# A change to a kernel

A Trainium2 kernel in Tile. Each change is traced through the code before it is run; then its result is given, and at the end why.

## The inputs

From the reference program:

~~~python
D_MODEL = 1024
BATCH = 1
SEQ = 256
DEPTH = 1
CHUNK = 64
GMLP_BLOCK = 128
GMLP_GROUPS = 4
GMLP_WIDTH = D_MODEL
GMLP_GROUP_DIM = GMLP_WIDTH // GMLP_GROUPS
SB_HEADS = 16
SB_HEAD_DIM = 64
SB_WIDTH = SB_HEADS * SB_HEAD_DIM
SB_QBLOCK = 128
D_FF = 2816
N_BRANCHES = 2
D_IN = 2 * GMLP_WIDTH + 3 * SB_WIDTH + N_BRANCHES * D_MODEL
EPS = 1e-6
DEPTH_2 = 2
N_HEADS = 16
HEAD_DIM = D_MODEL // N_HEADS
D_FF_2 = 4 * D_MODEL
N_A_LAYERS = DEPTH_2 // 2
N_B_LAYERS = DEPTH_2 - N_A_LAYERS
MOBA_BLOCK = 256
MOBA_TOPK = 3
MOBA_Q_CHUNK = 16
FOX_Q_BLOCK = 128
RMS_EPS = 1e-6
NEG_INF = -1e30
_drawn_inputs = setup_inputs
def setup_inputs(seed=0):
    out = dict(first_inputs(seed))
    for name, value in second_inputs(seed + 1).items():
        if name != "x":
            out[name + "_2"] = value
    return out
def setup_inputs(seed=0):
    import zlib
    import numpy as np
    out = dict(_drawn_inputs(seed))
    spreads = {}
    factors = {'b_gate': 5.164,
     'gmlp_ln_g': 4.17,
     'gmlp_ln_b': 3.738,
     'ff2_norm': 2.975,
     'attn_norm_2': 8.0,
     'kv_norm_2': 8.0,
     'mlp_norm_2': 3.553,
     'final_norm_2': 2.854}
    for name, (base, spread) in spreads.items():
        noise = np.random.default_rng([zlib.crc32(name.encode()), seed]).standard_normal(out[name].shape)
        drawn = base * np.exp(spread * noise) if base else spread * noise
        out[name] = __import__('jax').numpy.asarray(drawn.astype(out[name].dtype))
    for name, factor in factors.items():
        out[name] = (out[name] * factor).astype(out[name].dtype)
    return out
~~~

## The kernel

This version passes the check below. Parts that the changes do not touch are left out, as marked.

~~~python
from contextlib import ExitStack
import concourse.bass as bass
import concourse.tile as tile
from concourse import mybir
from concourse._compat import with_exitstack
F32 = mybir.dt.float32
F32R = mybir.dt.float32r
BF = mybir.dt.bfloat16
I32 = mybir.dt.int32
AF = mybir.ActivationFunctionType
OP = mybir.AluOpType
AX = mybir.AxisListType
D = 1024
T = 256
DFF = 2816
# ... lines 16 to 24 stand in the diff
        self.tok, self.stagger = tok, stagger
        self.width = sum(c for _, _, c in srcs)
        self.banks = self.width // 256
        self.kph = 1024 // self.width
        self.ps = None
# ... lines 30 to 36 left out
    w_f_2, b_f_2, mlp_norm_2, w_up_2, w_down_2, final_norm_2,
    out,
):
    nc = tc.nc
    V, S, PE = nc.vector, nc.scalar, nc.tensor
    consts = ctx.enter_context(tc.tile_pool(name="consts", bufs=1))
    raws = ctx.enter_context(tc.tile_pool(name="raws", bufs=RAW))
    whis = ctx.enter_context(tc.tile_pool(name="whis", bufs=RING))
    wlos = ctx.enter_context(tc.tile_pool(name="wlos", bufs=RING))
    big = ctx.enter_context(tc.tile_pool(name="big", bufs=1))
    tmps = ctx.enter_context(tc.tile_pool(name="tmps", bufs=9))
    smalls = ctx.enter_context(tc.tile_pool(name="smalls", bufs=4))
    psum = ctx.enter_context(tc.tile_pool(name="psum", bufs=4, space=bass.MemoryType.PSUM))
    ctx.enter_context(tc.manual_schedule())
    def slot(i, shape, dt=F32, name="slot"):
        return big.tile(shape, dt, name=f"{name}{i}", tag=f"s{i}")
    def temp(dt=F32, name="tmp"):
        return tmps.tile([128, 768], dt, name=name, tag="tmp")
    def bank(ring):
        return psum.tile([128, 512], F32, name=f"ps{ring}", tag=f"ps{ring}")
    def raw32(ap):
        return ap.bitcast(F32)
    def v2(ap):
# ... lines 60 to 117 stand in the diff
            g.ps = [bank(g.ring) for _ in range(g.banks)]
            g.started = [False] * g.banks
        seq = [(h, kl) for h in hs for kl in range(g.kph)]
        def mm(b, dst, lhsT, rhs, stop):
# ... lines 122 to 128 stand in the diff
                col = kl * g.width + nt * 128
                wh, wl = hi_t[h][:, col:col + 128], lo_t[h][:, col:col + 128]
                xh, xl = g.xin(k, nt)
                dst = g.ps[b][:, j * T:(j + 1) * T]
                mm(b, dst, wh, xh, False)
# ... lines 134 to 140 stand in the diff
            xh, xl = xh[:, tok * 128:(tok + 1) * 128], xl[:, tok * 128:(tok + 1) * 128]
            for ch in range(nch):
                col = kl * g.width + ch * 512
                b = tok * nch + ch
                mm(b, g.ps[b], xh, hi_t[h][:, col:col + 512], False)
                mm(b, g.ps[b], xh, lo_t[h][:, col:col + 512], False)
            for ch in range(nch):
                col = kl * g.width + ch * 512
                b = tok * nch + ch
                mm(b, g.ps[b], xl, hi_t[h][:, col:col + 512], last)
        fn, n = (tsm, 2) if g.tok else (ws, g.banks)
# ... lines 152 to 161 left out
    ident = consts.tile([128, 128], F32)
    V.tensor_scalar(ident, jp, 0.0, None, op0=OP.is_equal)
    x_in = slot(0, [128, 2, D], name="xin")
    gains = consts.tile([128, 128], F32)
    V.memset(gains, 0.0)
    def rows(ap, r, n):
        S.dma_start(gains[r:r + n, :], bass.AP(tensor=ap.tensor, offset=ap.offset, ap=[[128, n], [1, 128]]))
    for t in range(2):
        for hf in range(2):
            (nc.sync if hf == 0 else S).dma_start(
                x_in[:, t, hf * 512:(hf + 1) * 512],
                bass.AP(tensor=x.tensor, offset=x.offset + t * 128 * D + hf * 512, ap=[[D, 128], [1, 512]]))
        if t == 0:
            rows(ff1_norm, 0, 8)
    for _ in range(RAW):
        pass
    G_FF1, G_MIX, G_FF2, G_FIN, G_AT, G_KV, G_MLP, G_BG = 0, 8, 16, 24, 32, 48, 56, 72
    rows(mix_norm, G_MIX, 8)
    rows(ff2_norm, G_FF2, 8)
    rows(final_norm, G_FIN, 8)
    rows(attn_norm_2, G_AT, 16)
    rows(kv_norm_2, G_KV, 8)
    rows(mlp_norm_2, G_MLP, 16)
# ... lines 185 to 187 left out
    wf_raw = consts.tile([128, 8, 16], F32)
    bf_col = consts.tile([16, 1], F32)
    S.dma_start(w_s, bass.AP(tensor=gmlp_w_s.tensor, offset=gmlp_w_s.offset,
                             ap=[[128, 128], [128 * 128, 4], [1, 128]]))
    S.dma_start(bs_bc, bass.AP(tensor=gmlp_b_s.tensor, offset=gmlp_b_s.offset,
                               ap=[[0, 128], [128, 4], [1, 128]]))
    S.dma_start(wf_raw, bass.AP(tensor=w_f_2.tensor, offset=w_f_2.offset,
                                ap=[[16, 128], [128 * 16, 8], [1, 16]]))
    S.dma_start(bf_col, bass.AP(tensor=b_f_2.tensor, offset=b_f_2.offset, ap=[[1, 16], [1, 1]]))
    gcol = consts.tile([128, 128], F32)
    gfa = consts.tile([128, 8], F32)
    ones = consts.tile([128, 128], F32)
    V.memset(ones, 1.0)
    eps = consts.tile([128, 1], F32)
    V.memset(eps, EPS)
    one = ones[:, 0:1]
    zero = consts.tile([128, 1], F32)
    V.memset(zero, 0.0)
    xT = consts.tile([128, 8, T], F32)
# ... lines 207 to 234 left out
    def scaled(dst, src, cols, k):
        hh, hl = dst
        S.activation(hh[:, k, :], src, AF.Copy, scale=cols[:, k:k + 1])
        V.scalar_tensor_tensor(hl[:, k, :], src, cols[:, k:k + 1], raw32(hh[:, k, :]),
                               op0=OP.mult, op1=OP.subtract)
# ... lines 240 to 313 stand in the diff
    cur = {}
    def hn_in(k, nt):
        return cur["hn"][0][:, k, :], cur["hn"][1][:, k, :]
    def fixed_in(name):
        def f(k, nt):
            h, l = cur[name]
            return h[k // 8][:, k % 8, :], l[k // 8][:, k % 8, :]
        return f
    def hidden(name, his, los):
        def mk():
# ... lines 324 to 342 stand in the diff
        for i in range(6):
            c0 = 512 * i
            w = min(512, DFF - c0)
            g = add(Group(r, [(wg, c0, w), (wu, c0, w)], 8, hn_in))
            if first is None:
                first = g
                at(g.u0, hidden(name, his, los))
# ... lines 350 to 356 stand in the diff
    ff1 = ffn(A, "ffa", g1, u1, d1, (1, 2, 3), (4, 5, 6))
    def resid_to(g, alpha, bases):
        def f():
            outs = []
            cur["hn"] = hn_tiles()
            outs.append((cur["hn"], bases[0]()))
# ... lines 363 to 369 stand in the diff
    gates = [add(Group((B, A)[i], [(win, 5120 + i * D, D)], 8, hn_in)) for i in range(2)]
    norm_at(gates[0].u0, A, cols=True)
    at(gates[0].u0 + 1, late_consts)
    at(gates[0].u0 + 1, w_s_prep, A)
    lnp = {}
# ... lines 375 to 379 left out
    def gate_evac(g, i, b):
# ... lines 381 to 383 left out
        V.tensor_mul(v2(t[:, :512]), v2(g.ps[b]), bc2(R["bc"]))
        for j in range(2):
            nt = 2 * b + j
            S.activation(cur["gate", i][:, nt, :], t[:, j * T:(j + 1) * T], AF.Sigmoid,
                         bias=gcol[:, G_BG + 8 * i + nt:G_BG + 8 * i + nt + 1])
# ... lines 389 to 391 left out
    gv = add(Group(B, [(win, D, D)], 8, hn_in, tok=True))
    gu = add(Group(A, [(win, 0, D)], 8, hn_in))
    def gv_evac(b):
        if b == 0:
            cur["gv"] = slot(8, [128, 2, D], name="gv")
        t, ch = divmod(b, 2)
# ... lines 398 to 402 left out
        V.tensor_mul(v2(t[:, :512]), v2(gu.ps[b]), bc2(R["bc"]))
        S.activation(cur["u"][:, 2 * b:2 * b + 2, :], v2(t[:, :512]), AF.Gelu)
    def ln_stats():
        mv = smalls.tile([128, 8, 2], F32, name="mv", tag="mv", bufs=1)
        for i in range(8):
            t, g = divmod(i, 4)
            st = smalls.tile([128, 6], F32, name="st", tag="st", bufs=4)
            V.bn_stats(st, cur["gv"][:, t, g * 256:(g + 1) * 256])
            V.bn_aggr(mv[:, i, :], st)
        rs = smalls.tile([128, 8], F32, name="lnr", tag="lnr", bufs=1)
# ... lines 413 to 427 stand in the diff
        for j in range(2):
            ct = 2 * b + j
            for n in range(2):
                PE.matmul(p[:, (2 * j + n) * 128:(2 * j + n + 1) * 128],
                          cur["gv"][:, n, ct * 128:(ct + 1) * 128], wmT[:, b, :], start=True, stop=True)
    def spatial_evac(b):
# ... lines 434 to 436 left out
        V.tensor_add(t[:, :512].rearrange("p (a b) -> p a b", a=4),
                     cur["sp", b].rearrange("p (a b) -> p a b", a=4),
                     bs_bc[:, b, None, :].to_broadcast([128, 4, 128]))
        V.tensor_mul(v2(t[:, :512]), v2(t[:, :512]), cur["u"][:, 2 * b:2 * b + 2, :])
        split(cur["ya"][0][:, 2 * b:2 * b + 2, :], cur["ya"][1][:, 2 * b:2 * b + 2, :], v2(t[:, :512]))
# ... lines 442 to 472 stand in the diff
            at(g.u1, v_evac, g, ch, vslot)
            vs.append(g)
        vs = []
        qk(0)
        qk(1)
        vg(0)
        qk(2)
        vg(1)
        qk(3)
        return qs, vs
# ... lines 483 to 489 stand in the diff
        return us
# ... lines 491 to 497 stand in the diff
            PE.matmul(O[64 * h:64 * h + 64, 0:256], vv[:, 0, c:c + 64], w[:, h * 384:h * 384 + 256],
                      start=True, stop=False, skip_group_check=True)
        for h in range(2):
            c = (2 * p + h) * 64
# ... lines 502 to 508 stand in the diff
                rw = slice(64 * h, 64 * h + 64)
                PE.matmul(banks[h][:, c:c + n], left[i][rw, cl:cl + 128], right[j][rw, cr:cr + n],
                          start=start and i + j == 0, stop=i == 1, skip_group_check=True)
    sb = {}
    def stick_1(ring, p):
        qh, ql, kh, kl = qk_of(p)
        hb = [bank(ring), bank(ring)]
        sb[p] = hb
        scores(hb, 0, 256, (kh, kl), (qh, ql), 0, 0, True)
        scores(hb, 256, 128, (kh, kl), (qh, ql), 128, 128, False)
        a = temp(name="za")
        for h in range(2):
            PE.matmul(v2(hb[h])[:, :, 0:128], identb, maskS, start=False, stop=True, skip_group_check=True)
# ... lines 522 to 537 stand in the diff
        for h in range(2):
            o = h * 384
            for i, s in enumerate(sb[p, "s"]):
                PE.matmul(hb[h][:, :384], tri, s[:, o:o + 384], start=False, stop=False, skip_group_check=True)
            for i, s in enumerate(sb[p, "s"]):
                PE.matmul(hb[h][:, 128:256], nones, s[:, o + 256:o + 384], start=False, stop=i == 1,
# ... lines 544 to 561 stand in the diff
        V.tensor_mul(ga, ga, v2(g.ps[b]))
    for i, g in enumerate(brA):
        for b in range(2):
# ... lines 565 to 582 stand in the diff
        scores(hb, 0, 256, (qh, ql), (kh, kl), 128, 0, True)
        scores(hb, 256, 128, (qh, ql), (kh, kl), 0, 0, False)
# ... lines 585 to 592 stand in the diff
                                       accum_out=mx[:, 2 * h + j:2 * h + j + 1])
        V.tensor_scalar(mx, mx, -1.0, None, op0=OP.mult)
        sb[p, "s"] = (s, mx)
    def soft_2(p):
        s, mx = sb[p, "s"]
        sm = smalls.tile([128, 4], F32, name="sm", tag="smx", bufs=3)
        V.memset(sm, 0.0)
# ... lines 600 to 607 stand in the diff
        s = sb[p, "s"][0]
        w = temp(name="pw")
        for h in range(2):
            o = h * 384
            PE.transpose(hb[h][:, 0:128], s[:, o + 256:o + 384], ident)
            PE.transpose(hb[h][:, 128:256], s[:, o:o + 128], ident)
            PE.transpose(hb[h][:, 256:384], s[:, o + 128:o + 256], ident)
# ... lines 615 to 622 stand in the diff
    def fox_bias(h, bt):
        ncb = cur["ncb"][h // 8][:, h % 8, :]
        ct = cur["ct"]
        V.scalar_tensor_tensor(bt[:, :256], ncb, ct[:, 1, h:h + 1], maskA[:, :256], op0=OP.add, op1=OP.add)
# ... lines 627 to 637 stand in the diff
        for i in range(4):
            g = add(Group(r, [(w, D * i, D)], 8, hn_in))
            if i == 0:
                at(g.u0, hidden(name, his, los))
                norm_at(g.u0, other[r])
            def evac(g=g, i=i, b=0):
                t = temp(name="rl")
# ... lines 645 to 674 stand in the diff
            PE.matmul(p[:, :T], wf[:, 0, k, :], h, start=k == 0, stop=False, skip_group_check=True)
            PE.matmul(p[:, :T], wf[:, 0, k, :], l, start=False, stop=False, skip_group_check=True)
            PE.matmul(p[:, :T], wf[:, 1, k, :], h, start=False, stop=k == 7, skip_group_check=True)
        fx["p"] = p
# ... lines 679 to 707 stand in the diff
        ct = smalls.tile([128, 2, 16], F32, name="ct", tag="ct", bufs=1)
# ... lines 709 to 715 stand in the diff
            p = bank(B)
            for i in range(2):
                h = 2 * b + i
                for c, s in enumerate((ch, cl)):
                    PE.matmul(p[:, i * T:(i + 1) * T], sel[:, h, :], s[:, :T], start=c == 0, stop=c == 1,
                              skip_group_check=True)
            dst = cur["ncb"][b // 4][:, 2 * b % 8:2 * b % 8 + 2, :]
            if b % 2:
                V.tensor_copy(dst, v2(p))
# ... lines 725 to 738 stand in the diff
    fin = {}
    def x_back():
        fin["x"] = slot(2, [128, 2, D], name="xtok")
        fin["g"] = big.tile([128, D], F32, name="fing", tag="hnh")
        fin["sq"] = big.tile([128, D], F32, name="finsq", tag="hnl")
        S.dma_start(fin["g"], bass.AP(tensor=final_norm_2.tensor, offset=final_norm_2.offset,
                                      ap=[[0, 128], [1, D]]))
        for b in range(4):
            t, hf = divmod(b, 2)
# ... lines 748 to 752 left out
    def finish():
        for t in range(2):
            ss = smalls.tile([128, 2], F32, name="ss", tag="ss", bufs=2)
            V.memset(ss, 0.0)
            xt = fin["x"][:, t, :]
            for hf in range(2):
                xh = xt[:, hf * 512:(hf + 1) * 512]
                V.tensor_add(xh, xh, last.ps[2 * t + hf])
# ... lines 761 to 767 stand in the diff
                (nc.sync if hf else S).dma_start(
                    bass.AP(tensor=out.tensor, offset=out.offset + t * 128 * D + hf * 512,
                            ap=[[D, 128], [1, 512]]), xh)
    at(last.u1, finish)
    for _ in range(RAW):
        issue_dma()
    p = bank(B)
    PE.transpose(p[:, :128], gains, ident)
    V.tensor_copy(gcol[:, 0:8], p[:, 0:8])
    cur["hn"] = hn_tiles()
    for b in range(4):
        p = bank(A)
        for j in range(2):
            k = 2 * b + j
            for t in range(2):
                PE.transpose(p[:, j * T + t * 128:j * T + (t + 1) * 128], x_in[:, t, k * 128:(k + 1) * 128], ident)
        V.tensor_copy(xT[:, 2 * b:2 * b + 2, :], v2(p))
        for k in (2 * b, 2 * b + 1):
            scaled(cur["hn"], xT[:, k, :], gcol, k)
    def all_gains():
        p = bank(B)
        PE.transpose(p[:, :128], gains, ident)
        V.tensor_copy(gcol[:, 8:128], p[:, 8:128])
        V.tensor_mul(gfa, gcol[:, G_FIN:G_FIN + 8], gcol[:, G_AT:G_AT + 8])
# ... lines 792 to 797 stand in the diff
    for u in sorted(events):
        assert u < len(units), u
_INS = [
# ... lines 801 to 806 left out
def kernel(**inputs):
# ... lines 808 to 814 left out
    for name in _INS:
        a = _np.ascontiguousarray(inputs[name])
        arrays[f"in_{name}_dram"] = a
        args.append(nc.dram_tensor(f"in_{name}_dram", a.shape, _mybir.dt.from_np(a.dtype), kind="ExternalInput").ap())
    for i, (shape, dtype) in enumerate(_OUTS):
        dt = _mybir.dt.from_np(_np.dtype(dtype))
        args.append(nc.dram_tensor(f"out_{i}_dram", shape, dt, kind="ExternalOutput").ap())
# ... lines 822 to 826 left out
~~~

## The check

Each version is built for the chip and then run in the instruction-level simulator with its race detector on. The run must end, and the outputs must be finite and agree with the reference within bounds. A version can fail by a data race, a semaphore race, a deadlock, NaN or inf, wrong values, a read of memory that it has not written, or a refusal by the build. The simulator fills memory that was never written with NaN and refuses most reads of bytes that still belong to an earlier tile. Tile gives a tile its slot at its first write; tiles of one tag take their slots in the order in which the code first writes them, while other ready work may be reordered; a deadlock over slots is found when the kernel is built.

## Change 1, to the kernel above

~~~diff
--- before.py
+++ after.py
@@ -16,9 +16,9 @@
 DFF2 = 4096
 EPS = 1e-6
 NEG = -1e30
-RAW = 4
-RING = 4
-AHEAD = 2
+RAW = 6
+RING = 5
+AHEAD = 3
 class Group:
     def __init__(self, ring, srcs, ktiles, xin, tok=False, stagger=False):
         self.ring, self.srcs, self.ktiles, self.xin = ring, srcs, ktiles, xin
@@ -60,58 +60,52 @@
         return ap.rearrange("p (a b) -> p a b", a=2)
     def bc2(ap):
         return ap[:, None, :].to_broadcast([128, 2, T])
-    chunks, halves, units, events = [], [], [], {}
+    halves, units, events, before = [], [], {}, {}
     def at(u, fn, *a):
         events.setdefault(int(u), []).append((fn, a))
+    def pre(u, fn, *a):
+        before.setdefault(int(u), []).append((fn, a))
     def add(g):
         g.u0 = len(units)
-        kk = 2 * g.kph
-        nch = g.ktiles // kk
-        for c in range(nch):
-            chunks.append((g, c * kk, kk))
-            hs = []
-            for i in range(2):
-                hs.append(len(halves))
-                halves.append((len(chunks) - 1, i, g, c * kk + i * g.kph))
-            if g.stagger and c == nch - 1:
-                units.append((g, hs))
-            else:
-                units.extend((g, [h]) for h in hs)
+        hs = []
+        for k0 in range(0, g.ktiles, g.kph):
+            hs.append(len(halves))
+            halves.append((g, k0))
+        n = len(hs) - (2 if g.stagger else 0)
+        units.extend((g, [h]) for h in hs[:n])
+        if g.stagger:
+            units.append((g, hs[n:]))
         g.u1 = len(units) - 1
         return g
     raw_t, hi_t, lo_t = {}, {}, {}
     state = {"split": 0, "dma": 0}
     def issue_dma():
-        c = state["dma"]
-        if c >= len(chunks):
+        h = state["dma"]
+        if h >= len(halves):
             return
         state["dma"] += 1
-        g, k0, kk = chunks[c]
-        t = raws.tile([128, kk, g.width], F32, name="raw", tag="raw")
-        raw_t[c] = t
-        step = 1 if c == 0 else kk
-        for k in range(0, kk, step):
-            off = 0
-            for ap, c0, cols in g.srcs:
-                ld = ap.shape[1]
-                nc.sync.dma_start(
-                    t[:, k:k + step, off:off + cols],
-                    bass.AP(tensor=ap.tensor, offset=ap.offset + (k0 + k) * 128 * ld + c0,
-                            ap=[[ld, 128], [128 * ld, step], [1, cols]]))
-                off += cols
+        g, k0 = halves[h]
+        t = raws.tile([128, g.kph, g.width], F32, name="raw", tag="raw")
+        raw_t[h] = t
+        off = 0
+        for ap, c0, cols in g.srcs:
+            ld = ap.shape[1]
+            nc.sync.dma_start(
+                t[:, :, off:off + cols],
+                bass.AP(tensor=ap.tensor, offset=ap.offset + k0 * 128 * ld + c0,
+                        ap=[[ld, 128], [128 * ld, g.kph], [1, cols]]))
+            off += cols
     def split_to(n):
         while state["split"] <= min(n, len(halves) - 1):
             h = state["split"]
             state["split"] += 1
-            c, i, g, _ = halves[h]
-            src = raw_t[c].rearrange("p k c -> p (k c)")[:, i * 1024:(i + 1) * 1024]
+            src = raw_t.pop(h).rearrange("p k c -> p (k c)")
             hi = whis.tile([128, 1024], F32R, name="whi", tag="whi")
             lo = wlos.tile([128, 1024], F32R, name="wlo", tag="wlo")
             hi_t[h], lo_t[h] = hi, lo
             S.activation(hi, src, AF.Copy)
             V.tensor_sub(lo, src, raw32(hi))
-            if i == 1:
-                issue_dma()
+            issue_dma()
     def unit_mm(u):
         g, hs = units[u]
         if g.ps is None:
@@ -122,7 +116,7 @@
             PE.matmul(dst, lhsT, rhs, start=not g.started[b], stop=stop, skip_group_check=True)
             g.started[b] = True
         def ws(h, kl, b):
-            k = halves[h][3] + kl
+            k = halves[h][1] + kl
             last = k == g.ktiles - 1
             for j in range(2):
                 nt = 2 * b + j
@@ -134,7 +128,7 @@
                 mm(b, dst, wh, xl, False)
                 mm(b, dst, wl, xh, last and j == 1)
         def tsm(h, kl, tok):
-            k = halves[h][3] + kl
+            k = halves[h][1] + kl
             last = k == g.ktiles - 1
             nch = g.width // 512
             xh, xl = g.xin(k, 0)
@@ -240,74 +234,102 @@
     def split(hi, lo, src):
         S.activation(hi, src, AF.Copy)
         V.tensor_sub(lo, src, raw32(hi))
-    def resid(g, alpha, outs):
-        for b in range(4):
+    def resid(g, alpha, outs, banks):
+        for b in banks:
             xb = xT[:, 2 * b:2 * b + 2, :]
             V.scalar_tensor_tensor(xb, v2(g.ps[b]), alpha, xb, op0=OP.mult, op1=OP.add)
             for k in (2 * b, 2 * b + 1):
-                for dst, cols in outs:
-                    scaled(dst, xT[:, k, :], cols, k)
-    def sum_squares(acc, cols=None):
+                for (hh, _), cols in outs:
+                    S.activation(hh[:, k, :], xT[:, k, :], AF.Copy, scale=cols[:, k:k + 1])
+        for b in banks:
+            for k in (2 * b, 2 * b + 1):
+                for (hh, hl), cols in outs:
+                    V.scalar_tensor_tensor(hl[:, k, :], xT[:, k, :], cols[:, k:k + 1], raw32(hh[:, k, :]),
+                                           op0=OP.mult, op1=OP.subtract)
+    R = {}
+    def squares(cols=None):
         sq = []
         for b in range(4):
             t = temp(name="sq")
-            for j in range(2):
-                k = 2 * b + j
-                if cols is None:
-                    if j == 0:
-                        S.activation(v2(t[:, :512]), xT[:, k:k + 2, :], AF.Square)
-                else:
+            if cols is None:
+                S.activation(v2(t[:, :512]), xT[:, 2 * b:2 * b + 2, :], AF.Square)
+            else:
+                for j in range(2):
+                    k = 2 * b + j
                     S.activation(t[:, j * T:(j + 1) * T], xT[:, k, :], AF.Square, scale=cols[:, k:k + 1])
             sq.append(t[:, :512])
-            if b % 2:
-                V.tensor_add(sq[b - 1], sq[b - 1], sq[b])
+        return sq
+    def add_up(acc, sq):
+        V.tensor_add(sq[0], sq[0], sq[1])
+        V.tensor_add(sq[2], sq[2], sq[3])
         V.tensor_add(sq[0], sq[0], sq[2])
         V.tensor_add(acc, sq[0][:, :T], sq[0][:, T:])
-    def inv_sqrt(dst, src, ncol):
-        S.activation(dst, src, AF.Sqrt, bias=eps, scale=1.0 / D)
-        V.reciprocal(dst, dst)
-    R = {}
-    def norm_a(two=False):
-        R["acc"] = smalls.tile([128, 2, T], F32, name="acc", tag="acc", bufs=1)
-        sum_squares(R["acc"][:, 0, :])
+    def norm_at(u, ring, two=False, cols=False):
+        n = 512 if two else T
+        def a():
+            R["sq"] = squares()
+            R["acc"] = smalls.tile([128, 2, T], F32, name="acc", tag="acc", bufs=1)
+        def b():
+            add_up(R["acc"][:, 0, :], R["sq"])
+            if two:
+                R["sq"] = squares(gcol[:, G_FIN:G_FIN + 8])
+        def b2():
+            add_up(R["acc"][:, 1, :], R["sq"])
+        def c():
+            p = bank(ring)
+            R["p"] = p
+            PE.matmul(p[:, :n], ones, R["acc"].rearrange("p a t -> p (a t)")[:, :n], start=True, stop=True)
+            r = smalls.tile([128, T], F32, name="rstd", tag="rstd", bufs=2)
+            S.activation(r, p[:, :T], AF.Sqrt, bias=eps, scale=1.0 / D)
+            R["r"] = r
+        def d():
+            r = R["r"]
+            V.reciprocal(r, r)
+            if two:
+                r2 = smalls.tile([128, T], F32, name="rstd2", tag="rstd", bufs=2)
+                V.tensor_mul(r2, r, r)
+                V.tensor_mul(r2, r2, R["p"][:, T:])
+                S.activation(r2, r2, AF.Sqrt, bias=eps, scale=1.0 / D)
+                R["r2"] = r2
+            else:
+                e(r)
+        def d2():
+            r, r2 = R["r"], R["r2"]
+            V.reciprocal(r2, r2)
+            V.tensor_mul(r2, r2, r)
+            e(r2)
+        def d3(ks):
+            for k in ks:
+                V.scalar_tensor_tensor(xT[:, k, :], xT[:, k, :], gcol[:, G_FIN + k:G_FIN + k + 1], R["r"],
+                                       op0=OP.mult, op1=OP.mult)
+        def e(r):
+            R["bc"] = r
+            if cols:
+                rq = smalls.tile([128, T], F32, name="rq", tag="rq", bufs=1)
+                V.tensor_scalar(rq, r, 0.125, None, op0=OP.mult)
+                R["q"] = rq
+        def f():
+            r = R["bc"]
+            p = bank(ring)
+            for t in range(2):
+                PE.transpose(p[:, t * 128:(t + 1) * 128], r[:, t * 128:(t + 1) * 128], ident)
+            rc = smalls.tile([128, 2], F32, name="rcol", tag="rcol", bufs=2)
+            V.tensor_copy(rc, p[:, :T].rearrange("p (t c) -> p t c", t=2)[:, :, 0])
+            R["col"] = rc
+        at(u + 1, a)
+        at(u + 2, b)
         if two:
-            sum_squares(R["acc"][:, 1, :], gcol[:, G_FIN:G_FIN + 8])
-    def norm_b(ring, two=False, cols=False):
-        p = bank(ring)
-        n = 512 if two else T
-        PE.matmul(p[:, :n], ones, R["acc"].rearrange("p a t -> p (a t)")[:, :n], start=True, stop=True)
-        r = smalls.tile([128, T], F32, name="rstd", tag="rstd", bufs=2)
-        inv_sqrt(r, p[:, :T], T)
+            at(u + 3, b2)
+        v = u + 4 if two else u + 3
+        at(v, c)
+        at(v + 1, d)
         if two:
-            for k in range(8):
-                V.scalar_tensor_tensor(xT[:, k, :], xT[:, k, :], gcol[:, G_FIN + k:G_FIN + k + 1], r,
-                                       op0=OP.mult, op1=OP.mult)
-            r2 = smalls.tile([128, T], F32, name="rstd2", tag="rstd", bufs=2)
-            V.tensor_mul(r2, r, r)
-            V.tensor_mul(r2, r2, p[:, T:])
-            inv_sqrt(r2, r2, T)
-            V.tensor_mul(r2, r2, r)
-            r = r2
-        R["bc"] = r
+            at(v + 2, d2)
+            for i in range(4):
+                at(v + 3 + i, d3, (2 * i, 2 * i + 1))
+            v += 1
         if cols:
-            rq = smalls.tile([128, T], F32, name="rq", tag="rq", bufs=1)
-            V.tensor_scalar(rq, r, 0.125, None, op0=OP.mult)
-            R["q"] = rq
-            at(R["u"] + 1, norm_c, ring)
-    def norm_c(ring):
-        r = R["bc"]
-        p = bank(ring)
-        for t in range(2):
-            PE.transpose(p[:, t * 128:(t + 1) * 128], r[:, t * 128:(t + 1) * 128], ident)
-        rc = smalls.tile([128, 2], F32, name="rcol", tag="rcol", bufs=2)
-        V.tensor_copy(rc, p[:, :T].rearrange("p (t c) -> p t c", t=2)[:, :, 0])
-        R["col"] = rc
-    def norm_at(u, ring, two=False, cols=False):
-        def nb():
-            R["u"] = u + 2
-            norm_b(ring, two, cols)
-        at(u, norm_a, two)
-        at(u + 2, nb)
+            at(v + 2, f)
     def colsof(base, i=0):
         return gcol[:, base + 8 * i:base + 8 * i + 8]
     A, B = "A", "B"
@@ -324,19 +346,26 @@
             cur[name] = ([slot(i, [128, 8, T], F32R, name=name + "h") for i in his],
                          [slot(i, [128, 8, T], F32R, name=name + "l") for i in los])
         return mk
-    def put_hidden(name, nt, src):
+    def hid(name, nt):
         h, l = cur[name]
-        hv, lv = h[nt // 8][:, nt % 8:nt % 8 + 2, :], l[nt // 8][:, nt % 8:nt % 8 + 2, :]
-        split(hv, lv, src)
-    def swiglu_evac(g, n0, bg, bu, name):
+        return h[nt // 8][:, nt % 8:nt % 8 + 2, :], l[nt // 8][:, nt % 8:nt % 8 + 2, :]
+    def put_hidden(u, name, nt, src, fin=None):
+        hv, lv = hid(name, nt)
+        def lo():
+            V.tensor_sub(lv, src, raw32(hv))
+        S.activation(hv, src, AF.Copy)
+        pre(u + 1, lo)
+    def swiglu_evac(u, g, n0, bg, bu, name):
         r = bc2(R["bc"])
-        t, u = temp(name="gt"), temp(name="ut")
-        tv, uv = v2(t[:, :512]), v2(u[:, :512])
+        t, w = temp(name="gt"), temp(name="ut")
+        tv, uv = v2(t[:, :512]), v2(w[:, :512])
         V.tensor_mul(tv, v2(g.ps[bg]), r)
+        V.tensor_mul(uv, v2(g.ps[bu]), r)
         S.activation(tv, tv, AF.Silu)
-        V.tensor_mul(uv, v2(g.ps[bu]), r)
-        V.tensor_mul(uv, uv, tv)
-        put_hidden(name, n0, uv)
+        def b():
+            V.tensor_mul(uv, uv, tv)
+            put_hidden(u + 1, name, n0, uv)
+        pre(u + 1, b)
     def ffn(ring, name, wg, wu, wd, his, los):
         other = {A: B, B: A}
         r, first = ring, None
@@ -350,7 +379,7 @@
                 norm_at(g.u0, other[r])
             nb = g.banks // 2
             for b in range(nb):
-                at(g.u1 + b, swiglu_evac, g, 4 * i + 2 * b, b, nb + b, name)
+                at(g.u1 + b, swiglu_evac, g.u1 + b, g, 4 * i + 2 * b, b, nb + b, name)
             r = other[r]
         return add(Group(r, [(wd, 0, D)], DFF // 128, fixed_in(name), stagger=True))
     g1, u1, d1 = ff1_w_gate[0], ff1_w_up[0], ff1_w_down[0]
@@ -363,7 +392,8 @@
             if len(bases) > 1:
                 cur["hn2"] = (slot(6, [128, 8, T], F32R, name="kvh"), slot(7, [128, 8, T], F32R, name="kvl"))
                 outs.append((cur["hn2"], bases[1]()))
-            resid(g, alpha, outs)
+            resid(g, alpha, outs, (0, 1))
+            at(g.u1 + 1, resid, g, alpha, outs, (2, 3))
         at(g.u1, f)
     resid_to(ff1, 0.5, [lambda: colsof(G_MIX)])
     win = w_in[0]
@@ -413,15 +443,16 @@
         S.activation(rs, mv[:, :, 1], AF.Sqrt, bias=eps, scale=1.0)
         V.reciprocal(rs, rs)
         lnp["mv"], lnp["rs"] = mv, rs
-    def ln_apply(t):
-        for g in range(4):
+    def ln_apply(hf, t):
+        for g in (2 * hf, 2 * hf + 1):
             i = 4 * t + g
             xg = cur["gv"][:, t, g * 256:(g + 1) * 256]
             V.tensor_scalar(xg, xg, lnp["mv"][:, i, 0:1], lnp["rs"][:, i:i + 1],
                             op0=OP.subtract, op1=OP.mult)
-        xt = cur["gv"][:, t, :]
-        V.tensor_mul(xt, xt, lnp["t"][:, 0, :])
-        V.tensor_add(xt, xt, lnp["t"][:, 1, :])
+        c = slice(hf * 512, (hf + 1) * 512)
+        xt = cur["gv"][:, t, c]
+        V.tensor_mul(xt, xt, lnp["t"][:, 0, c])
+        V.tensor_add(xt, xt, lnp["t"][:, 1, c])
     def spatial_pe(b):
         p = bank(A)
         cur["sp", b] = p
@@ -442,31 +473,39 @@
     for b in range(4):
         at(gv.u1 + (b + 1) // 2, gv_evac, b)
         at(gu.u1 + (b + 1) // 2, gu_evac, b)
-    at(gu.u1 + 2, ln_stats)
-    for t in range(2):
-        at(gu.u1 + 3 + t, ln_apply, t)
+    pre(gu.u1 + 3, ln_stats)
+    for i in range(4):
+        pre(gu.u1 + 4 + i, ln_apply, i // 2, i % 2)
     for b in range(4):
-        at(gu.u1 + 5 + b // 2, spatial_pe, b)
-        at(gu.u1 + 6 + b // 2, spatial_evac, b)
-    def qk_evac(g, gi, slots):
+        at(gu.u1 + 6 + b // 2 * 2, spatial_pe, b)
+        pre(gu.u1 + 7 + b // 2 * 2, spatial_evac, b)
+    def qk_evac(u, g, gi, slots):
         qk = slot(slots[gi % 2], [128, 4, 2, T], F32R, name="qk")
+        ts = []
+        cur.pop(("qk", gi), None)
         for i in range(2):
-            t = temp(name="qkt")
-            V.tensor_mul(v2(t[:, :512]), v2(g.ps[i]), bc2(R["q"] if i == 0 else R["bc"]))
-            split(qk[:, 2 * i], qk[:, 2 * i + 1], v2(t[:, :512]))
-        cur["qk", gi] = qk
+            t = v2(temp(name="qkt")[:, :512])
+            V.tensor_mul(t, v2(g.ps[i]), bc2(R["q"] if i == 0 else R["bc"]))
+            S.activation(qk[:, 2 * i], t, AF.Copy)
+            ts.append(t)
+        def b():
+            for i in range(2):
+                V.tensor_sub(qk[:, 2 * i + 1], ts[i], raw32(qk[:, 2 * i]))
+            cur["qk", gi] = qk
+        pre(u + 1, b)
     def v_evac(g, ch, s):
         if ch == 0:
             cur["v"] = slot(s, [128, 2, D], name="v")
         for t in range(2):
             S.activation(cur["v"][:, t, ch * 512:(ch + 1) * 512], g.ps[t], AF.Copy, scale=R["col"][:, t:t + 1])
-    def qkv_groups(ring, wq, q0, wk, k0, wv, v0, kin, slots, vslot):
+    def qkv_groups(ring, wq, q0, wk, k0, wv, v0, kin, slots, vslot, wait=0):
         def xin(k, nt):
             return hn_in(k, nt) if nt < 2 else kin(k, nt)
         qs = []
         def qk(gi):
             g = add(Group(ring, [(wq, q0 + 256 * gi, 256), (wk, k0 + 256 * gi, 256)], 8, xin))
-            at(g.u1, qk_evac, g, gi, slots)
+            g.ev = max(g.u1, qs[0].u0 + wait + gi if qs else g.u0 + wait)
+            at(g.ev, qk_evac, g.ev, g, gi, slots)
             qs.append(g)
         def vg(ch):
             g = add(Group(ring, [(wv, v0 + 512 * ch, 512)], 8, kin, tok=True))
@@ -483,7 +522,7 @@
     def pair_units(qs, vs, step, lag, first=1):
         us = []
         for p in range(8):
-            u = max(qs[p // 2].u1 + 1, vs[p // 4].u1 + 1 - lag, qs[0].u1 + first)
+            u = max(qs[p // 2].ev + 1, vs[p // 4].u1 + 1 - lag, qs[0].u0 + first)
             if us:
                 u = max(u, us[-1] + step)
             us.append(u)
@@ -491,7 +530,7 @@
     def qk_of(p):
         qk = cur["qk", p // 2]
         return [qk[:, i, p % 2, :] for i in range(4)]
-    def pv(p, w, O, name):
+    def pv(u, p, w, O, name):
         vv = cur["v"]
         for h in range(2):
             c = (2 * p + h) * 64
@@ -502,7 +541,10 @@
             PE.matmul(O[64 * h:64 * h + 64, 128:256], vv[:, 1, c:c + 64], w[:, h * 384 + 256:h * 384 + 384],
                       start=False, stop=True, skip_group_check=True)
         oh, ol = cur[name]
-        split(oh[0][:, p, :], ol[0][:, p, :], O[:, 0:256])
+        S.activation(oh[0][:, p, :], O[:, 0:256], AF.Copy)
+        def lo():
+            V.tensor_sub(ol[0][:, p, :], O[:, 0:256], raw32(oh[0][:, p, :]))
+        pre(u + 1, lo)
     def scores(banks, c, n, left, right, cl, cr, start):
         for i, j in ((0, 0), (0, 1), (1, 0)):
             for h in range(2):
@@ -522,16 +564,21 @@
             V.tensor_scalar(a[:, h * 384:h * 384 + 384], hb[h][:, :384], 30.0, None, op0=OP.min)
         sb[p, "a"] = a
     def stick_2(p):
-        hb = sb[p]
         a = sb[p, "a"]
         S.activation(a, a, AF.Exp)
         S.activation(a, a, AF.Ln, bias=one)
+    def stick_2b(p):
+        hb = sb[p]
+        a = sb[p, "a"]
         for h in range(2):
             ah = a[:, h * 384:h * 384 + 384]
             V.tensor_max(ah, hb[h][:, :384], ah)
         h, l = temp(F32R, name="sph"), temp(F32R, name="spl")
-        split(h, l, a)
+        S.activation(h, a, AF.Copy)
         sb[p, "s"] = (h, l)
+    def stick_2c(p):
+        h, l = sb[p, "s"]
+        V.tensor_sub(l, sb[p, "a"], raw32(h))
     def stick_3(p):
         hb = sb[p]
         w = temp(name="sw")
@@ -544,18 +591,22 @@
                           skip_group_check=True)
             S.activation(w[:, o:o + 384], hb[h][:, :384], AF.Exp)
         sb[p, "w"] = w
-    def stick_4(p):
-        pv(p, sb[p, "w"], sb[p][0], "yb")
+    def stick_4(u, p):
+        pv(u, p, sb[p, "w"], sb[p][0], "yb")
     qs, vs = qkv_groups(B, win, 2048, win, 3072, win, 4096, hn_in, (6, 8), 5)
     at(qs[0].u1, hidden("yb", (1,), (2,)))
     brA = [add(Group(B, [(w_branch_a[0], 512 * i, 512)], 8,
                      lambda k, nt: (cur["ya"][0][:, k, :], cur["ya"][1][:, k, :]))) for i in range(2)]
     brB = add(Group(B, [(w_branch_b[0], 0, D)], 8, fixed_in("yb"), stagger=True))
-    for p, u in enumerate(pair_units(qs, vs, 2.9, 4, 5)):
+    pus = pair_units(qs, vs, 3, 3, 10)
+    at(pus[0], S.preload_act_table_set, "natural_log_exp_and_others")
+    for p, u in enumerate(pus):
         at(u, stick_1, A, p)
-        at(u + 1, stick_2, p)
-        at(u + 3, stick_3, p)
-        at(u + 4, stick_4, p)
+        at(u, stick_2, p)
+        pre(u + 1, stick_2b, p)
+        pre(u + 2, stick_2c, p)
+        at(u + 2, stick_3, p)
+        at(u + 3, stick_4, u + 3, p)
     def brA_evac(g, i, b):
         n0 = 4 * i + 2 * b
         ga = cur["gate", 0][:, n0:n0 + 2, :]
@@ -565,18 +616,26 @@
             at(g.u1, brA_evac, g, i, b)
     def brB_evac():
         cur["mg"] = ([slot(3, [128, 8, T], F32R, name="mgh")], [slot(4, [128, 8, T], F32R, name="mgl")])
+        ts = []
         for b in range(4):
-            t = temp(name="mt")
-            tv = v2(t[:, :512])
+            tv = v2(temp(name="mt")[:, :512])
             V.tensor_mul(tv, cur["gate", 1][:, 2 * b:2 * b + 2, :], v2(brB.ps[b]))
             V.tensor_add(tv, tv, cur["gate", 0][:, 2 * b:2 * b + 2, :])
-            put_hidden("mg", 2 * b, tv)
+            S.activation(hid("mg", 2 * b)[0], tv, AF.Copy)
+            ts.append(tv)
+            if b % 2:
+                for c in (b - 1, b):
+                    V.tensor_sub(hid("mg", 2 * c)[1], ts[c], raw32(hid("mg", 2 * c)[0]))
     at(brB.u1, brB_evac)
     wout = add(Group(A, [(w_out[0], 0, D)], 8, fixed_in("mg"), stagger=True))
     resid_to(wout, 1.0, [lambda: colsof(G_FF2)])
     ff2 = ffn(B, "ffb", ff2_w_gate[0], ff2_w_up[0], ff2_w_down[0], (5, 6, 7), (8, 0, 1))
     resid_to(ff2, 0.5, [lambda: gfa])
-    def soft_1(ring, p, bias):
+    def soft_0(p, bias):
+        sb[p, "b"] = [temp(name="bt") for _ in range(2)]
+        for h in range(2):
+            bias(2 * p + h, sb[p, "b"][h])
+    def soft_1(ring, p):
         qh, ql, kh, kl = qk_of(p)
         hb = [bank(ring), bank(ring)]
         sb[p] = hb
@@ -585,8 +644,7 @@
         s = temp(name="sc")
         mx = smalls.tile([128, 4], F32, name="mx", tag="mx", bufs=3)
         for h in range(2):
-            bt = temp(name="bt")
-            bias(2 * p + h, bt)
+            bt = sb[p, "b"][h]
             for j, (a, b) in enumerate(((0, 256), (256, 384))):
                 V.tensor_tensor_reduce(s[:, h * 384 + a:h * 384 + b], hb[h][:, a:b], bt[:, a:b], scale=1.0,
                                        scalar=-3e38, op0=OP.add, op1=OP.max,
@@ -600,8 +658,11 @@
         cols = ((0, 256), (256, 384), (384, 640), (640, 768))
         for i, (a, b) in enumerate(cols):
             S.activation(s[:, a:b], s[:, a:b], AF.Exp, bias=mx[:, i:i + 1], accum_out=sm[:, i:i + 1])
+        sb[p, "m"] = sm
+    def soft_2b(p):
+        s, sm = sb[p, "s"][0], sb[p, "m"]
         V.reciprocal(sm, sm)
-        for i, (a, b) in enumerate(cols):
+        for i, (a, b) in enumerate(((0, 256), (256, 384), (384, 640), (640, 768))):
             V.tensor_scalar(s[:, a:b], s[:, a:b], sm[:, i:i + 1], None, op0=OP.mult)
     def soft_3(p):
         hb = sb[p]
@@ -615,8 +676,8 @@
         S.activation(w[:, :384], hb[0][:, :384], AF.Copy)
         V.tensor_copy(w[:, 384:], hb[1][:, :384])
         sb[p, "w"] = w
-    def soft_4(p, name):
-        pv(p, sb[p, "w"], sb[p][0], name)
+    def soft_4(u, p, name):
+        pv(u, p, sb[p, "w"], sb[p][0], name)
     slopes = [2.0 ** (-8.0 * (i + 1) / 16) for i in range(16)]
     def moba_bias(h, bt):
         V.scalar_tensor_tensor(bt[:, :384], dist, -slopes[h], maskA, op0=OP.mult, op1=OP.add)
@@ -627,11 +688,13 @@
         V.scalar_tensor_tensor(bt[:, 256:384], ncb[:, :128], ct[:, 0, h:h + 1], maskA[:, 256:],
                                op0=OP.add, op1=OP.add)
     def soft_attention(qs, vs, ring, name, bias, first):
-        for p, u in enumerate(pair_units(qs, vs, 2, 3, first)):
-            at(u, soft_1, ring, p, bias)
-            at(u + 1, soft_2, p)
+        for p, u in enumerate(pair_units(qs, vs, 2, 2, first)):
+            pre(u, soft_0, p, bias)
+            at(u, soft_1, ring, p)
+            at(u, soft_2, p)
+            pre(u + 1, soft_2b, p)
             at(u + 2, soft_3, p)
-            at(u + 3, soft_4, p, name)
+            at(u + 3, soft_4, u + 3, p, name)
     def mlp(ring, name, w, his, los):
         other = {A: B, B: A}
         r = ring
@@ -645,30 +708,34 @@
                 tv = v2(t[:, :512])
                 V.scalar_tensor_tensor(tv, v2(g.ps[b]), 0.0, bc2(R["bc"]), op0=OP.max, op1=OP.mult)
                 S.activation(tv, tv, AF.Square)
-                put_hidden(name, 8 * i + 2 * b, tv)
+                pre(g.u1 + b + 1, put_hidden, g.u1 + b + 1, name, 8 * i + 2 * b, tv)
             for b in range(4):
-                at(g.u1 + b // 2, evac, g, i, b)
+                at(g.u1 + b, evac, g, i, b)
             r = other[r]
         return r
     wqkv = moba_w_qkv_2[0]
-    qs, vs = qkv_groups(A, wqkv, 0, wqkv, D, wqkv, 2 * D, hn_in, (3, 4), 2)
+    qs, vs = qkv_groups(A, wqkv, 0, wqkv, D, wqkv, 2 * D, hn_in, (3, 4), 2, wait=7)
     norm_at(qs[0].u0, B, two=True, cols=True)
     at(qs[0].u1, hidden("oa", (5,), (6,)))
     wo = add(Group(A, [(w_o_2[0], 0, D)], 8, fixed_in("oa"), stagger=True))
-    soft_attention(qs, vs, B, "oa", moba_bias, 1)
+    soft_attention(qs, vs, B, "oa", moba_bias, 8)
     resid_to(wo, 1.0, [lambda: colsof(G_MLP)])
     r = mlp(B, "ma", w_up_2[0], (7, 8, 0, 1), (2, 3, 4, 5))
     dn = add(Group(r, [(w_down_2[0], 0, D)], 32, fixed_in("ma"), stagger=True))
     resid_to(dn, 1.0, [lambda: colsof(G_AT, 1), lambda: colsof(G_KV)])
     def kv_in(k, nt):
         return cur["hn2"][0][:, k, :], cur["hn2"][1][:, k, :]
-    qs, vs = qkv_groups(A, fox_w_q_2[0], 0, w_kv_2, 0, w_kv_2, D, kv_in, (0, 1), 8)
+    qs, vs = qkv_groups(A, fox_w_q_2[0], 0, w_kv_2, 0, w_kv_2, D, kv_in, (0, 1), 8, wait=5)
     norm_at(qs[0].u0, B, cols=True)
     fx = {}
+    def fox_f0():
+        fx["wf"] = wf = slot(2, [128, 2, 8, 128], F32R, name="wf")
+        nc.gpsimd.memset(raw32(wf), 0.0)
+        split(wf[:, 0, :, 0:16], wf[:, 1, :, 0:16], wf_raw)
+        fx["sel"] = sel = slot(3, [128, 16, 128], F32R, name="sel")
+        V.tensor_copy(sel, ident[:, 0:16, None].to_broadcast([128, 16, 128]))
     def fox_f1():
-        wf = slot(2, [128, 2, 8, 128], F32R, name="wf")
-        V.memset(raw32(wf), 0.0)
-        split(wf[:, 0, :, 0:16], wf[:, 1, :, 0:16], wf_raw)
+        wf = fx["wf"]
         p = bank(B)
         for k in range(8):
             h, l = kv_in(k, 0)
@@ -679,29 +746,36 @@
     def fox_f2():
         f = temp(name="f")
         a = temp(name="fa")
-        V.tensor_mul(f[:16, :T], fx["p"][:16, :T], R["bc"][:16, :])
-        V.tensor_scalar(f[:16, :T], f[:16, :T], bf_col[:, 0:1], None, op0=OP.add)
-        V.tensor_scalar(a[:16, :T], f[:16, :T], -30.0, None, op0=OP.max)
-        S.activation(a[:16, :T], a[:16, :T], AF.Exp, scale=-1.0)
-        S.activation(a[:16, :T], a[:16, :T], AF.Ln, bias=one[:16])
-        V.scalar_tensor_tensor(f[:16, :T], a[:16, :T], -1.0, f[:16, :T], op0=OP.mult, op1=OP.min)
+        V.memset(f[:16, :128], 0.0)
+        V.memset(a[:16, :128], 0.0)
+        fv, av = f[:16, 128:384], a[:16, 128:384]
+        V.tensor_mul(fv, fx["p"][:16, :T], R["bc"][:16, :])
+        V.tensor_scalar(fv, fv, bf_col[:, 0:1], None, op0=OP.add)
+        V.tensor_scalar(av, fv, -30.0, None, op0=OP.max)
+        S.activation(av, av, AF.Exp, scale=-1.0)
+        S.activation(av, av, AF.Ln, bias=one[:16])
+        fx["f"] = (f, a)
+    def fox_f2b():
+        f, a = fx["f"]
+        fv, av = f[:16, 128:384], a[:16, 128:384]
+        V.scalar_tensor_tensor(fv, av, -1.0, fv, op0=OP.mult, op1=OP.min)
         src, dst = f, a
         n = 1
         while n < T:
-            V.tensor_copy(dst[:16, :n], src[:16, :n])
-            V.tensor_add(dst[:16, n:T], src[:16, n:T], src[:16, :T - n])
+            V.tensor_add(dst[:16, 128:384], src[:16, 128:384], src[:16, 128 - n:384 - n])
             src, dst = dst, src
             n *= 2
-        fx["c"] = src
+        fx["c"] = src[:16, 128:384]
     def fox_f3():
-        sel = slot(3, [128, 16, 128], F32R, name="sel")
-        V.tensor_copy(sel, ident[:, 0:16, None].to_broadcast([128, 16, 128]))
-        cpad = temp(name="cpad")
+        fx["cpad"] = cpad = temp(name="cpad")
         V.memset(cpad[:, :512], 0.0)
-        V.tensor_copy(cpad[:16, :T], fx["c"][:16, :T])
+        V.tensor_copy(cpad[:16, :T], fx["c"])
         V.tensor_scalar(cpad[:16, T:512], cpad[:16, :T], -1.0, None, op0=OP.mult)
         ch, cl = temp(F32R, name="cph"), temp(F32R, name="cpl")
         split(ch[:, :T], cl[:, :T], cpad[:, T:512])
+        fx["cc"] = (fx["sel"], ch, cl)
+    def fox_f3b():
+        cpad = fx["cpad"]
         p = bank(B)
         for t in range(2):
             PE.transpose(p[:, t * 128:(t + 1) * 128], cpad[:, t * 128:(t + 1) * 128], ident)
@@ -709,7 +783,6 @@
         V.tensor_copy(ct, p[:, :T].rearrange("p (t c) -> p t c", t=2)[:, :, 0:16])
         cur["ct"] = ct
         cur["ncb"] = [slot(4, [128, 8, T], name="ncb"), slot(5, [128, 8, T], name="ncb")]
-        fx["cc"] = (sel, ch, cl)
     def fox_f4(j):
         sel, ch, cl = fx["cc"]
         for b in range(4 * j, 4 * j + 4):
@@ -725,14 +798,18 @@
             else:
                 S.activation(dst, v2(p), AF.Copy)
     u = qs[0].u0
-    at(u + 1, fox_f1)
-    at(u + 3, fox_f2)
-    at(u + 5, fox_f3)
-    at(u + 6, fox_f4, 0)
-    at(u + 7, fox_f4, 1)
-    at(u + 7, hidden("ob", (2,), (3,)))
+    at(u, fox_f0)
+    at(u + 2, fox_f1)
+    at(u + 5, S.preload_act_table_set, "natural_log_exp_and_others")
+    at(u + 5, fox_f2)
+    pre(u + 7, fox_f2b)
+    pre(u + 8, fox_f3)
+    at(u + 9, fox_f3b)
+    at(u + 10, fox_f4, 0)
+    at(u + 11, fox_f4, 1)
+    at(u + 11, hidden("ob", (2,), (3,)))
     wo = add(Group(A, [(w_o_2[1], 0, D)], 8, fixed_in("ob"), stagger=True))
-    soft_attention(qs, vs, B, "ob", fox_bias, 6)
+    soft_attention(qs, vs, B, "ob", fox_bias, 13)
     resid_to(wo, 1.0, [lambda: colsof(G_MLP, 1)])
     r = mlp(B, "mb", w_up_2[1], (8, 0, 1, 4), (5, 6, 7, 3))
     last = add(Group(r, [(w_down_2[1], 0, D)], 32, fixed_in("mb"), tok=True, stagger=True))
@@ -761,7 +838,8 @@
                 S.activation(fin["sq"][:, hf * 512:(hf + 1) * 512], xh, AF.Square, accum_out=ss[:, hf:hf + 1])
             r = smalls.tile([128, 1], F32, name="fr", tag="fr", bufs=2)
             V.tensor_add(r, ss[:, 0:1], ss[:, 1:2])
-            inv_sqrt(r, r, 1)
+            S.activation(r, r, AF.Sqrt, bias=eps, scale=1.0 / D)
+            V.reciprocal(r, r)
             for hf in range(2):
                 xh = xt[:, hf * 512:(hf + 1) * 512]
                 V.scalar_tensor_tensor(xh, xh, r, fin["g"][:, hf * 512:(hf + 1) * 512], op0=OP.mult, op1=OP.mult)
@@ -792,6 +870,8 @@
     at(4, all_gains)
     for u in range(len(units)):
         split_to(units[u][1][0] + AHEAD)
+        for fn, a in before.get(u, []):
+            fn(*a)
         unit_mm(u)
         for fn, a in events.get(u, []):
             fn(*a)
~~~

### Trace

Step 1. The diff in order.
- Constants: RAW 4→6, RING 4→5, AHEAD 2→3 (tags `raw`, `whi`, `wlo`).
- `add`/`issue_dma`/`split_to`: one raw tile `[128, g.kph, g.width]` per half; a `before` table is added.
- `resid`: banks (0,1) at u1, banks (2,3) at u1+1; hi first, then lo.
- `norm_at`: cut into a..f, holding `R["sq"]`, `R["p"]`, `R["r"]`.
- swiglu, `put_hidden`, `evac`: the lo and product parts move to `pre`.
- `ln_apply` by halves; spatial at +6 and +8.
- `qk_evac` at `g.ev`; `pair_units` retimed.
- stick, soft and `pv` split; activation tables preloaded; biases in `soft_0`.
- fox: f0..f4, a padded scan, GpSimd memset.
- `finish`: square root inlined. The main loop runs `before` ahead of `unit_mm`.

Step 2. Space. A raw tile was 2·kph·width·4 = 8192 bytes per partition and is now 4096. Raw: 4·8192 = 32768 becomes 6·4096 = 24576. whi and wlo: 2·4·4096 = 32768 becomes 2·5·4096 = 40960. The sum stays 65536.

Step 3. Weight ring. Unit u splits up to h+3. Half 5 takes the slot of half 0 at unit 2, after unit 0's matmuls. A stagger unit at h uses h and h+1; the next, at h+2, splits to h+5, whose slot belonged to h. That is 5 slots, each freed by emitted readers. Raw: `raw_t.pop(h)`, both readers, then `issue_dma()` for h+6, in the slot just read. With width 1024, kph=1 and the unit-count middle dim is legal; DFF gives 22 halves, the last two in one unit.

Step 4. Does `resid` at u1+1 come too late? The next group's unit u0 reads k=0 (width 1024) or k=0,1 (width 512). Banks 2,3 produce k=4..7 in the event of u0; the first reader is u0+2. The next group lies on the other PSUM ring each time: ff1 A→gates B, wout A→ffb B, ff2 B→qkv A, wo A→mlp B, dn B→qkv A. Norm `a` at u0+1 follows the last write to xT.

Step 5. Norm. Two-norm: c at U+4, d at U+5, d2 at U+6, d3 at U+7..10, f at U+7. `qk_evac` 0 has ev = max(U+3, U+7), after `R["q"]`. QK group 1 holds two A banks and is evacuated at U+8; v0 takes group 0's banks at U+8, after the U+7 event; qk2 takes group 1's at U+12. Temps: four `sq` tiles, then four more after the first are summed; 8 of 9. `w_s_prep` sits between a and b of gates[0]; its temp count is left out, so nothing is concluded from it.

Step 6. Hidden values. FFN group 5 has width 512, nb=1: product and hi at u1+1, lo at u1+2, for k=20,21, which the down group reads last. The MLP's last bank: `evac` at u1+3, hi at +4, lo at +5, for k=30,31 of a 32-unit group. Each `pre` call made while running unit u targets u+1, so no list grows past its turn.

Step 7. LN and spatial, G = gu.u1. Half 0 is applied at pre G+4, G+5; `spatial_pe` 0,1 at G+6 reads columns 0..511. Half 1 at pre G+6, G+7; PE at G+8. qk 1 goes to slot 8 (gv's) at ev = G+8: `spatial_pe` was registered first, so gv's readers precede it. The slots of `lnp["t"]` and `u` stand in omitted lines.

Step 8. Stick, U = qs[0].u0: pairs at 10,13,16,19,22,25,28,31. qk2 replaces qk0 at 15, qk3 replaces qk1 at 23; readers are at 10,13 and 16,19. v is ready at 11 and 19, pv begins at 13 and 25. Pair 7: pv 34, lo pre 35; brB reads k=7 in unit 38. A banks: lo at pre u+4, reuse at u+6.

Step 9. MoBA: pairs at 10,12,14,16,18,20,24,26. Pair 7: pv at 29, lo at pre 30, and k=7 is read by unit 30, whose `before` list runs first. Banks B: lo reads O at pre u+4; pair p+2 allocates in the event of u+4 at the earliest.

Step 10. Fox scan. The pads `[:16, :128]` of f and a are both zeroed; the largest shift n=128 reads 0..255. Eight steps between distinct tiles leave a right prefix sum in f. `sel` and `wf` are written at U, before U+2 and U+10. `fx["p"]` is the first of three B banks by U+5. cpad lives to U+9, ch and cl to U+11, with no temps between. GpSimd memsets SBUF only, and Tile orders the split behind it.

Step 11. Fox pairs with first=13: 13,15,17,19,21,23,25,27. `qk_evac` for gi=2 has ev = max(U+15, U+7) = U+15 and takes slot 0, held by qk0. Pair 1 also runs `soft_1` at U+15, reading `cur["qk", 0]`. `qk_evac` was registered first, so the new tile's first write is emitted before the old tile's last reads. Is that a cycle? ScalarE's copy into slot 0 must wait for pair 1's score matmuls. Those need qk0 (written at U+5), and two B banks last read by the `fox_f4` copies of U+11. Ahead of them on PE are unit 15 and pair 0's transposes, whose `s` was finished at U+14, and whose banks were last read by `soft_1` of pair 0. None waits for the blocked ScalarE copy. The release depends on all accessors, so the write waits rather than clobbers. There is no dependency cycle unless the builder under `manual_schedule` demands strict emission order across engines, which no printed line settles.

Step 12. Correction to step 11's reach: slot 1 (qk3 at U+23) has readers at 17 and 19, so only slot 0 is affected. Pair 7: pv 30, lo pre 31; the wo unit with k=7 is U+30, whose `unit_mm` runs before the event of U+30. wo starts at U+24: k0..k5 fill 24..29, and the stagger unit 30 reads k=6,7. Pair 7 stands at u=27, so `soft_4` is emitted at event 30, after `unit_mm(30)` has already read `oh[0][:, 7, :]`. Recheck of us: p4 = max(16,18,21)=21, p5 = 23, p6 = max(24,25)=25, p7 = 27. The read of k=7 of "ob" therefore precedes its only write. The old timing gave pair 7 at 26, pv at 29, split in the same event.

Step 13. Pair 6: pv 28, lo pre 29, in time. For pair 7, slots 2 and 3 have been given to `ob` by pair 0, but columns of k=7 were never written in that tile: the bytes are left from `wf`/`sel`. The matmul in unit 30 reads unwritten parts of the new tile, and the later write is ordered only as a write after read. This is certain on every schedule.

Step 14. Ranking. The fault met first is the read of `ob` at k=7 before its write; the tight slot 0 order of step 11 could surface earlier as a build deadlock but is only possible. Forecast: a read of memory not yet written for that tile.

Verdict before the run: it reads memory that it has not written, or goes out of bounds (chance of passing: 4 in 100).

### Result

The version read memory that it had not written, or went out of bounds.

~~~text
RuntimeError: Attempt to read data for sbuf tensor obh2_11463 (id: 1309) accessed memory that's potentially conflicting with
  - wf2_10995 (line 52, id: 1251)
~~~

## Trying a fix

Steps 12 and 13 found this. obh2 is the hi half of "ob" in slot 2, whose k=7 bytes wf2 still owns at unit U+30. The repair must emit pair 7's write and its `lo` sooner; starting the pairs at 12 does so and keeps their spacing.

~~~diff
--- before.py
+++ after.py
@@ -810,5 +810,5 @@
     at(u + 11, hidden("ob", (2,), (3,)))
     wo = add(Group(A, [(w_o_2[1], 0, D)], 8, fixed_in("ob"), stagger=True))
-    soft_attention(qs, vs, B, "ob", fox_bias, 13)
+    soft_attention(qs, vs, B, "ob", fox_bias, 12)
     resid_to(wo, 1.0, [lambda: colsof(G_MLP, 1)])
     r = mlp(B, "mb", w_up_2[1], (8, 0, 1, 4), (5, 6, 7, 3))
~~~

Pairs stand at U+12, 14 up to 26; pair 7's `pv` falls at U+29 and its `lo` before unit U+30. Pair 0 follows `fox_f4` at U+11, and pair 1 reads slot 0 at U+14, ahead of qk2 at U+15. Temps and banks then follow the even MoBA spacing. The risk left is a later fault, likely around `x_back`, whose event line is left out; it weighs little. Chance of passing: 85 in 100.

The patched version passed the check.

The run confirms that with starts from U+12 the check finds no fault, so the risk at the left-out event line of `x_back` did not come true; it was not run on a chip. The patch cures the fault by emitting both halves of pair 7 before unit U+30. It gives up one unit between `fox_f4` at U+11 and pair 0; the `pre` split of `pv` and the other changes stay. The MoBA spacing is not even, as the try calls it: its pairs have a gap of four units from 20 to 24, while the patched fox pairs stand two units apart throughout.

## Why change 1 failed

The rule that decides the case is in the main loop: it calls `unit_mm(u)` before `events.get(u, [])`, so a value written in the event of a unit comes too late for the matmuls of that same unit. The ban on reading an earlier tile's bytes comes from the stated check. Before the change, pair 7 stood at 26 and `soft_4` at 29, with both halves written in that event.

On a chip (not run), the projection would multiply leftover `wf` bytes for pair 7, so the values would be wrong.

The trace in hindsight. The forecast was right. Step 12 decided it, by recounting `pair_units` and placing event 30 after `unit_mm(30)`. Step 13 named the leftover bytes. One count is false: step 6 calls the MLP down group a 32-unit group, but its 32 k-tiles fill 31 units, because `add` puts the last two halves in one stagger unit. That last unit still reads k=30 and 31 long after they are written, so the conclusion of the step holds.

Step 11 left open whether the `qk_evac` write to slot 0 at U+15, emitted ahead of pair 1's score reads, could stop the build. The simulator reached the `ob` read, so that order caused no build deadlock. The patched version no longer has it, since pair 1 starts at 14.

Step 5 said that the temps of `w_s_prep`, and step 7 that the slots of `lnp["t"]` and `u`, stand in omitted lines. The run of the patched version showed no fault there.

To carry over. When a change retimes producers in a unit-indexed schedule, compute the last producer's event and the unit of its first reader, including a stagger unit that pulls the last k-tiles together. Then check whether the loop emits events before or after that unit's matmuls.
